# A change to a kernel

A Trainium2 kernel in raw Bass. Each change is traced through the code before it is run; then its result is given, and at the end why.

## The inputs

From the reference program:

~~~python
D_MODEL = 1024
BATCH = 1
SEQ = 512
DEPTH = 1
DEC_BATCH = 8
DEC_SEQ = 4
PAST_LEN = 2048
PAGE_SIZE = 128
SSD_HEADS = 8
SSD_HEAD_DIM = 64
SSD_INNER = SSD_HEADS * SSD_HEAD_DIM
SSD_GROUPS = 2
SSD_STATE = 128
SSD_CONV = 4
SSD_CHUNK = 128
CONV_DIM = SSD_INNER + 2 * SSD_GROUPS * SSD_STATE
ATT_HEADS = 8
ATT_HEAD_DIM = 64
ATT_INNER = ATT_HEADS * ATT_HEAD_DIM
IDX_HEADS = 8
IDX_DIM = 64
TOPK_MAX = 256
Q_BLOCK = 128
N_BUCKETS = 32
MAX_DISTANCE = 128
MEM_TOKENS = 256
MEM_HEADS = 4
MEM_HEAD_DIM = 128
MEM_INNER = MEM_HEADS * MEM_HEAD_DIM
PEER_HEADS = 8
PEER_KEYS = 128
PEER_EXPERTS = PEER_KEYS * PEER_KEYS
PEER_HALF = 128
PEER_QDIM = 2 * PEER_HALF
PEER_TOPK = 16
PEER_BLOCK = 128
MIX_WIDTH = SSD_INNER + ATT_INNER
IN_SPLITS = (SSD_INNER, CONV_DIM, SSD_HEADS, ATT_INNER, ATT_INNER, ATT_INNER, IDX_HEADS * IDX_DIM, IDX_DIM, IDX_HEADS)
IN_COLS = sum(IN_SPLITS)
ALPHA = (2.0 * DEPTH) ** 0.25
BETA = (8.0 * DEPTH) ** -0.25
LN_EPS = 1e-5
~~~

The reference program's inputs, by name, type and shape:

~~~text
x_prompt: float32 [1, 512, 1024]
mem_prompt: float32 [1, 256, 1024]
x_sample: float32 [8, 4, 1024]
cache_k: float32 [161, 128, 8, 64]
cache_v: float32 [161, 128, 8, 64]
cache_kidx: float32 [161, 128, 64]
cache_mem_k: float32 [8, 256, 4, 128]
cache_mem_v: float32 [8, 256, 4, 128]
state_ssm: float32 [8, 8, 64, 128]
state_conv: float32 [8, 3, 1024]
page_table: int32 [8, 16]
w_in: float32 [1024, 3664]
conv_w: float32 [4, 1024]
conv_b: float32 [1024]
dt_bias: float32 [8]
a_log: float32 [8]
d_skip: float32 [8]
ssd_norm_w: float32 [512]
rel_bias: float32 [32, 8]
w_out: float32 [1024, 1024]
ln1_g: float32 [1024]
ln1_b: float32 [1024]
w_cq: float32 [1024, 512]
w_ck: float32 [1024, 512]
w_cv: float32 [1024, 512]
w_co: float32 [512, 1024]
ln2_g: float32 [1024]
ln2_b: float32 [1024]
peer_wq: float32 [1024, 2048]
peer_subkeys: float32 [8, 2, 128, 128]
peer_u: float32 [16384, 1024]
peer_v: float32 [16384, 1024]
ln3_g: float32 [1024]
ln3_b: float32 [1024]
~~~

## The kernel

This version passes the check below. Parts that the changes do not touch are left out, as marked.

~~~python
import itertools
from contextlib import ExitStack
import numpy as np
import concourse.bass as bass
from concourse import mybir
F32 = mybir.dt.float32
F32R = mybir.dt.float32r
I32 = mybir.dt.int32
U32 = mybir.dt.uint32
ALU = mybir.AluOpType
ACT = mybir.ActivationFunctionType
AX_X = mybir.AxisListType.X
P = 128
D = 1024
KD = D // P
# ... lines 16 to 29 left out
PH, NKEYS, TOPK = 8, 128, 16
# ... lines 31 to 51 left out
def cols(t):
    return slice(t * P, t * P + rows(t))
# ... lines 54 to 59 left out
    def __call__(self, ins, sem=None):
        sem = self.own if sem is None else sem
        self.count_up(ins, sem)
        self.eng.wait_ge(sem, self.count[id(sem)])
class Ctx:
# ... lines 65 to 71 left out
    def keep(self, stack, name, shape, side="left"):
        return stack.enter_context(self.nc.sbuf_tensor(name, shape, F32, side=side))
    def sem(self, name, software_dma=False):
        s = self.nc.alloc_semaphore(name)
        if not software_dma:
            self.sems.append(s)
        return s
# ... lines 79 to 105 left out
def load_kidx(c, eng, first, end, arrived):
    for n in range(first, min(end, NB * NPAGE)):
        b, j = n // NPAGE, n % NPAGE
        half = slice(HD * (b % 2), HD * (b % 2) + HD)
# ... lines 110 to 112 left out
def stage_front(c):
# ... lines 114 to 116 left out
    with ExitStack() as es:
        def sb(name, shape, dt=F32):
            return es.enter_context(nc.sbuf_tensor(name, shape, dt))
# ... lines 120 to 195 left out
        with nc.Block() as block:
# ... lines 197 to 251 left out
            def _(pe):
# ... lines 253 to 395 left out
                def token_scores(t):
                    nk = (t + 1) * P
                    for h in range(H):
                        n, half = t * H + h, slice(HD * (h % 2), HD * (h % 2) + HD)
# ... lines 400 to 612 left out
            def _(dve):
# ... lines 614 to 669 left out
                for t in range(NTILE):
# ... lines 671 to 684 left out
                    link(V.tensor_tensor(dte[0:n, :], last_[0:n, :], acum[0:n, :], ALU.subtract))
                    for q in range(2):
                        link(V.tensor_tensor(seg[0:n, 4 * q:4 * q + 4, 0:n],
                                             bank[2 + q][0:n, 0:4 * n].rearrange("p (h i) -> p h i", h=4),
                                             acum[0:n, 4 * q:4 * q + 4].unsqueeze(2).to_broadcast([n, 4, n]),
                                             ALU.subtract))
# ... lines 691 to 807 left out
def stage_attention(c):
# ... lines 809 to 820 left out
    with ExitStack() as es:
        def sb(name, shape, dt=F32):
            return es.enter_context(nc.sbuf_tensor(name, shape, dt))
# ... lines 824 to 872 left out
        def unit(kind, i, b):
# ... lines 874 to 892 left out
        with nc.Block() as block:
# ... lines 894 to 905 left out
            def _(pe):
                def qk(t, h):
                    n, half, nk = t * H + h, slice(HD * (h % 2), HD * (h % 2) + HD), (t + 1) * P
# ... lines 909 to 985 left out
                def k_step(i):
# ... lines 987 to 998 left out
                    for b in range(HB):
                        pe.wait_ge(*arrived(unit(0, i, b)))
                    for k in range(4):
                        for b in range(HB):
                            kk = slot(unit(0, i, b)).rearrange("p (j k n) -> p k j n", j=UP, k=4)
# ... lines 1004 to 1049 left out
                def v_step(i):
# ... lines 1051 to 1053 left out
                    for b in range(HB):
                        pe.wait_ge(*arrived(unit(1, i, b)))
                    for j in range(UP):
                        for b in range(HB):
                            ins = nc.tensor.matmul(bank[7 - g][b * HT:(b + 1) * HT, :],
                                                   PTS[:, q * UP + j, b * HT:(b + 1) * HT],
                                                   slot(unit(1, i, b))[:, j * 512:(j + 1) * 512],
# ... lines 1061 to 1200 left out
            def _(dve):
# ... lines 1202 to 1280 left out
                def sample_threshold():
# ... lines 1282 to 1286 left out
                    while d:
# ... lines 1288 to 1342 left out
def layer_norm(c, link, r, mv, n, gb, out, pre, sqrt_done, count, done):
# ... lines 1344 to 1350 left out
    link(V.scalar_tensor_tensor(r[0:n, :], r[0:n, :], mv[0:n, 12:13], gb[0:n, 0], ALU.subtract, ALU.mult))
# ... lines 1352 to 1354 left out
def stage_mix_memory(c):
# ... lines 1356 to 1358 left out
    with ExitStack() as es:
        def sb(name, shape, dt=F32):
            return es.enter_context(nc.sbuf_tensor(name, shape, dt))
# ... lines 1362 to 1389 left out
        with nc.Block() as block:
# ... lines 1391 to 1683 left out
            def _(dve):
                V = nc.vector
                link = Link(dve, d_own)
                def norm1(i):
# ... lines 1688 to 1690 left out
                    for half in range(2):
                        cs = slice(half * 512, (half + 1) * 512)
# ... lines 1693 to 1697 left out
                def norm2(i):
                    n = rows(i)
                    dve.wait_ge(s["co_mm"], i + 1)
                    for half in range(2):
                        cs = slice(half * 512, (half + 1) * 512)
# ... lines 1703 to 1746 left out
class Router:
    def __init__(self, c, dve, link):
        self.c, self.V, self.link = c, c.nc.vector, link
    def top16(self, val, idx, x):
        V, link = self.V, self.link
        link(V.max(val[:, 0:8], x))
        link(V.max_index(idx[:, 0:8], val[:, 0:8], x))
        link(V.match_replace(x, val[:, 0:8], x, PICKED))
        link(V.max(val[:, 8:16], x))
        link(V.max_index(idx[:, 8:16], val[:, 8:16], x))
    def part(self, x, found, head, res, part):
        V, link, b = self.V, self.link, self.c.route
        i16, gi = found
        i = head % BATCH
        if part == 0:
            self.top16(b.v16[:, 0], i16[:, i, 0], x[:, 0:NKEYS])
        elif part == 1:
            self.top16(b.v16[:, 1], i16[:, i, 1], x[:, NKEYS:2 * NKEYS])
            link(V.tensor_tensor(b.cand[:].rearrange("p (a b) -> p a b", a=TOPK),
                                 b.v16[:, 0].unsqueeze(2).to_broadcast([P, TOPK, TOPK]),
                                 b.v16[:, 1].unsqueeze(1).to_broadcast([P, TOPK, TOPK]), ALU.add))
        else:
            self.top16(res[:, 2, head * TOPK:(head + 1) * TOPK], gi[:, i], b.cand[:])
    def head(self, x, found, head, res):
        for part in range(3):
            self.part(x, found, head, res, part)
    def convert(self, found, n):
        V, link, b = self.V, self.link, self.c.route
        i16, gi = found
        link(V.tensor_scalar(b.ab[:, 0:n, 0], gi[:, 0:n], 4, None, ALU.logical_shift_right))
        link(V.tensor_scalar(b.ab[:, 0:n, 1], gi[:, 0:n], TOPK - 1, None, ALU.bitwise_and))
        link(V.tensor_copy(b.abf[:, 0:n], b.ab[:, 0:n]))
        link(V.tensor_copy(b.i16f[:, 0:n], i16[:, 0:n]))
    def pick(self, head, res):
        V, link, b, i = self.V, self.link, self.c.route, head % BATCH
        link(V.tensor_tensor(b.eq[:].rearrange("p q s n -> p (q s) n"),
                             b.abf[:, i].rearrange("p q s -> p (q s)").unsqueeze(2).to_broadcast([P, 2 * TOPK, TOPK]),
                             self.c.iota[:, 0:TOPK].unsqueeze(1).to_broadcast([P, 2 * TOPK, TOPK]), ALU.is_equal))
        link(V.tensor_tensor(b.eq[:], b.eq[:], b.i16f[:, i].unsqueeze(2).to_broadcast([P, 2, TOPK, TOPK]), ALU.mult))
        link(V.reduce_sum(res[:, 0:2, head * TOPK:(head + 1) * TOPK], b.eq[:], AX_X))
    def rows_of(self, res, first, n, out):
        V, link, b, s = self.V, self.link, self.c.route, slice(first, first + n)
        link(V.scalar_tensor_tensor(b.idf[:, 0:n], res[:, 1, s], float(NKEYS), res[:, 0, s], ALU.mult, ALU.add))
        src = b.idf[:, 0:n]
        link(V.tensor_copy(out, src.rearrange("p (g s) -> p g s", s=GS) if n == 64 else src), self.c.ids_ready)
class RouteBuffers:
    def __init__(self, c, stack):
        def sb(name, shape, dt=F32):
            return stack.enter_context(c.nc.sbuf_tensor(name, shape, dt))
        self.v16, self.cand = sb("v16", [P, 2, TOPK]), sb("cand", [P, TOPK * TOPK])
        self.first, self.second, self.sample = ((sb("i16_" + n, [P, k, 2, TOPK], U32), sb("gi_" + n, [P, k, TOPK], U32))
                                                for n, k in (("first", BATCH), ("second", BATCH), ("sample", 2)))
        self.ab, self.abf = sb("ab", [P, BATCH, 2, TOPK], U32), sb("abf", [P, BATCH, 2, TOPK])
        self.i16f, self.eq = sb("i16f", [P, BATCH, 2, TOPK]), sb("eq", [P, 2, TOPK, TOPK])
        self.res = c.vecs[:, 0:3 * PH * TOPK].rearrange("p (q n) -> p q n", q=3)
        self.idf = c.vecs[:, 3 * PH * TOPK:3 * PH * TOPK + 64]
        self.SS = sb("S_sample", [P, 2, 2 * NKEYS])
BATCH = 4
ROUTED = 7
GS = 4
NG = NKEYS // GS
GR = GS + 1
def score_programs(c, room):
    nc, A, bank = c.nc, c.A, c.bank
    NJ = 2 * PH
    RING = WQ_RING
    S, hH, hL = c.S, c.hH, c.hL
    sizes = (RING * KD * P, NJ * NKEYS, 2 * NT, 2 * ROUTED * NKEYS)
    ends = list(itertools.accumulate(sizes))
    part = [room[:, end - n:end] for n, end in zip(sizes, ends)]
    wq = c.wq
    sk = part[1].rearrange("p (j n) -> p j n", j=NJ)
    qp = part[2].rearrange("p (i n) -> p i n", i=2)
    S0 = part[3]
    SS = c.route.SS
    sk_in, q_mm, q_ev = c.sem("sk_in"), c.sem("rq_mm"), c.sem("rq_ev")
    wq_in = c.wq_in
    s_mm, s_ev = c.sem("rs_mm"), c.sem("rs_ev")
    h_split, d_own = c.sem("h_split"), c.sem("score_dve")
    u, uH, uL = c.u, c.uH, c.uL
# ... lines 1827 to 1835 stand in the diff
                sp.wait_ge(q_mm, j - RING + 1)
                sp.dma_start(wq[:, j % RING], A["wq_blk"][j]).then_inc(wq_in[j % RING], 16)
            if j == 1:
                sp.dma_start(sk[:], A["subkeysT"]).then_inc(sk_in, 16)
        for q in range(1, 4):
            sp.dma_start(c.h[q * NS:(q + 1) * NS, STILE], c.h[0:NS, STILE]).then_inc(c.h_rep, 16)
        for n in range(RAW):
            sp.dma_start(u[:, n], A["uT"][n]).then_inc(c.u_in[n], 16)
    def pe_scores(pe):
        def scores(j):
            pe.wait_ge(q_ev, j + 1)
            if j == 0:
                pe.wait_ge(sk_in, 16)
            if j >= 2:
                pe.wait_ge(s_ev, 2 * (j - 1))
            quarter = slice(j // 2 % 4 * NS, (j // 2 % 4 + 1) * NS)
            for t in range(NTILE):
                dst = bank[4 + j % 2][:, t * P:(t + 1) * P] if t < STILE else bank[6 + j % 2][quarter, 0:P]
                ins = nc.tensor.matmul(dst, qp[:, j % 2, cols(t)], sk[:, j], start=True, stop=True)
            ins.then_inc(s_mm, 1)
        for j in range(NJ):
            pe.wait_ge(wq_in[j % RING], 16 * (j // RING + 1))
            if j >= 2:
                pe.wait_ge(q_ev, j - 1)
            for q in range(1 if j < EARLY_Q else 0, 2):
                for k in range(KD):
                    ins = nc.tensor.matmul(c.pair(j % 2)[:, q], wq[:, j % RING, k],
                                           c.hT[:, k, q * HALF:(q + 1) * HALF],
                                           start=k == 0, stop=k == KD - 1)
            ins.then_inc(q_mm, 1)
            if j:
                scores(j - 1)
        scores(NJ - 1)
    def act_scores(act):
        def scores(j):
            act.wait_ge(s_mm, j + 1)
            if j == 2 * ROUTED:
                act.wait_ge(h_split, 2 * KD)
            quarter = slice(j // 2 % 4 * NS, (j // 2 % 4 + 1) * NS)
            dst, i = (S0, j) if j < 2 * ROUTED else (c.S0_last, j - 2 * ROUTED)
            nc.scalar.activation(dst[:, i * NKEYS:(i + 1) * NKEYS], bank[4 + j % 2][:, 0:P], ACT.Copy)
            nc.scalar.activation(SS[quarter, j // 8, (j % 2) * NKEYS:(j % 2 + 1) * NKEYS],
                                 bank[6 + j % 2][quarter, 0:P], ACT.Copy).then_inc(s_ev, 1)
            nc.scalar.activation(S[:, :, j * NKEYS:(j + 1) * NKEYS],
                                 bank[4 + j % 2][:, P:STILE * P].rearrange("p (t n) -> p t n", t=STILE - 1),
                                 ACT.Copy).then_inc(s_ev, 1)
        for j in range(NJ):
            act.wait_ge(q_mm, j + 1)
            if j >= 2:
                act.wait_ge(s_mm, j - 1)
            nc.scalar.activation(qp[:, j % 2].rearrange("p (c t) -> p c t", c=2), c.pair(j % 2),
                                 ACT.Copy).then_inc(q_ev, 1)
            if j:
                scores(j - 1)
        for n in range(AHEAD):
            act.wait_ge(c.u_in[n], 16)
            nc.scalar.activation(uH[:, n], u[:, n], ACT.Copy).then_inc(c.u_hi, 1)
        scores(NJ - 1)
    def dve_scores(dve):
        V = nc.vector
        for k in range(KD):
            V.tensor_copy(hH[:, k], c.hT[:, k, P:SEQ]).then_inc(h_split, 1)
            dve.wait_ge(h_split, 2 * k + 1)
            V.tensor_tensor(hL[:, k], c.hT[:, k, P:SEQ], hH[:, k].bitcast(F32), ALU.subtract).then_inc(h_split, 1)
        dve.wait_ge(h_split, 2 * KD)
        b = c.route
        router = Router(c, dve, Link(dve, d_own))
        for h in range(ROUTED):
            dve.wait_ge(s_ev, 4 * (h + 1))
            keys = slice(h * 2 * NKEYS, (h + 1) * 2 * NKEYS)
            router.head(S0[:, keys], b.first, h, c.res0)
            router.head(S[:, 0, keys], b.second, h, b.res)
            if h == BATCH - 1:
                router.convert(b.first, BATCH)
                for i in range(BATCH):
                    router.pick(i, c.res0)
                router.rows_of(c.res0, 0, 64, c.ids[:, 0:NG // 2, 0:GS])
                router.convert(b.second, BATCH)
                for i in range(BATCH):
# ... lines 1915 to 1920 stand in the diff
ND = SEQ - P
GCOL = GS * ND
UNIT = 4
U_STEP = 4
TSTEP = P // (UNIT * U_STEP)
LEAD = 4
STEP_COLS = ((2, 1) * 4, (5, 5, 5, 5, 5, 5, 4, 4), (5,) * 8, (4, 3) * 4)
# ... lines 1928 to 1933 stand in the diff
RB = 3
# ... lines 1935 to 1941 stand in the diff
NDOT = NG * GR
def at(r, step, base):
    return base if r is None else r * step + base
def dot_at(k):
    return (k // GS, k % GS) if k < NG * GS else (k - NG * GS, GS)
def gather_u(c, pool, k):
    g, s = dot_at(k)
    pool.wait_ge(c.ids_ready, 1 + min(k // 64, 2))
    if k >= RG:
        pool.wait_ge(c.dot_done, k - RG + 1)
# ... lines 1952 to 1962 stand in the diff
    with ExitStack() as es:
        def sb(name, shape, dt=F32):
            return es.enter_context(nc.sbuf_tensor(name, shape, dt))
        u, uH, uL = c.u, c.uH, c.uL
        u_in, u_hi, u_split = c.u_in, c.u_hi, c.u_split
        a = c.acts
        slot_ij = c.bcol[:].rearrange("p b n -> p (b n)").rearrange("p (u q t) -> p u q t", u=PUNIT, q=2)
        slot_g = [c.tri, c.low]
        b = c.route
# ... lines 1972 to 1978 stand in the diff
            "g_pre", "g_exp", "res", "res_mm", "slots"))
        BUNIT = TB // UNIT
        NUNIT = ND // UNIT
        pool_scores, sp_scores, pe_scores, act_scores, dve_scores = score_programs(
            c, c.G[:])
        column = [bank[i] for i in (0, 1, 6, 7)]
        def gates_of(p):
            return c.res0[:, 2] if p == 0 else b.res[:, 2] if p < STILE else c.resS[:, 2]
        def steps(columns, dot, tile_pre, gates_out, tile_gates, slots_in, unit, route, flush):
            n = k = 0
            for n in range(LEAD):
                columns(n)
            n = LEAD
            for p in range(STILE):
                for st in range(TSTEP):
                    nc_, nd = STEP_COLS[p][st], STEP_DOTS[p][st]
                    routed, gates = st == (0 if p else 5), st == (0 if p else 7)
                    if routed:
                        tile_pre(p)
                    for i in range(max(U_STEP, nc_, nd)):
                        if i < nc_:
                            columns(n)
                            n += 1
                        if i < nd:
                            dot(k)
                            k += 1
                        if routed and i == 0:
                            gates_out(p)
                        if gates and i == 1:
                            tile_gates(p)
                        if st == 0 and i == 4 and p:
                            slots_in(p)
                        if st and i < U_STEP:
                            if p:
                                unit(p, st, i)
                            route(p, st, i)
                    if st == 0:
                        for i in range(U_STEP):
                            route(p, st, i)
                        for i in range(U_STEP if p else 0):
                            unit(p, st, i)
            tile_pre(STILE)
            for i, more in enumerate(TAIL_DOTS):
                columns(n)
                n += 1
                for _ in range(more):
                    dot(k)
                    k += 1
                flush(i)
                if i == 0:
                    gates_out(STILE)
                if i == 1:
                    tile_gates(STILE)
            assert n == NKEYS and k == NDOT
        def unit_of(p, st, i):
            return ((p - 1) * TSTEP + st) * U_STEP + i
        def nothing(*_):
            return None
        with nc.Block() as block:
            @block.sync
            def _(sp):
                sp_scores(sp)
                def columns(n):
                    if n >= RAW:
                        sp.wait_ge(u_split, n - RAW + 1)
                        sp.dma_start(u[:, n % RAW], A["uT"][n]).then_inc(u_in[n % RAW], 16)
                steps(columns, *[nothing] * 8)
                sp.wait_ge(res_ready, STILE)
                for j in range(2):
                    sp.dma_start(c.v_raw[j], A["v_rows"][j]).then_inc(c.v_in[j], 16)
                for i in range(2):
                    sp.wait_ge(G_stored[i], 16 * STORES * (NTB // 2))
                for i in range(RA):
                    sp.wait_ge(a_stored[i], 16 * len(range(i, GS, RA)))
                sp.dma_start(c.G_group[0], A["gates"][0]).then_inc(c.G_in[0], 16)
                sp.dma_start(c.a_group[0], A["acts"][0:GS].rearrange("j p t -> p j t")).then_inc(c.G_in[0], 16)
# ... lines 2055 to 2069 stand in the diff
                def high_u(n):
                    act.wait_ge(u_in[n % RAW], 16 * (n // RAW) + 16)
                    if n >= RU:
                        act.wait_ge(u_mm, n - RU + 1)
                    nc.scalar.activation(uH[:, n % RU], u[:, n % RAW], ACT.Copy).then_inc(u_hi, 1)
                def columns(n):
                    if n + AHEAD < NKEYS:
                        high_u(n + AHEAD)
                    act.wait_ge(u_mm, n + 1)
                    if n >= RA:
                        act.wait_ge(a_stored[n % RA], 16 * (n // RA))
                    nc.scalar.activation(a[:, n % RA], column[n % 4][:, 0:ND], ACT.Gelu_apprx_tanh).then_inc(u_act, 1)
                    act.wait_ge(u_act, n + 1)
                    act.dma_start(A["acts"][n], a[:, n % RA]).then_inc(a_stored[n % RA], 16)
                def gates_out(p):
                    act.wait_ge(g_pre, p + 1)
                    nc.scalar.activation(gates_of(p), gates_of(p), ACT.Exp).then_inc(g_exp, 1)
                def slots_in(p):
                    act.wait_ge(res_mm, p)
                    nc.scalar.activation(slot_g[0][:], bank[5][:, 2 * P:3 * P], ACT.Copy)
                    nc.scalar.activation(slot_g[1][:], bank[5][:, 2 * P:3 * P], ACT.Copy, scale=-1.0)
                    nc.scalar.activation(slot_ij.rearrange("p u q t -> p q u t"),
                                         bank[5][:, 0:2 * P].rearrange("p (q u t) -> p q u t", q=2, t=UNIT),
                                         ACT.Copy).then_inc(slots_ready, 1)
                def evict(n):
                    act.wait_ge(g_mm, n + 1)
                    blk, j = n // BUNIT, n % BUNIT
                    if j == 0 and blk >= 2:
                        act.wait_ge(G_stored[blk % 2], 16 * STORES * (blk // 2))
                    nc.scalar.activation(G[:, blk % 2, :, j * UNIT:(j + 1) * UNIT],
                                         bank[2 + n % RB].rearrange("p (j t) -> p j t", t=UNIT),
                                         ACT.Copy).then_inc(g_ev, 1)
                def store(blk, i):
                    if i == 0:
                        act.wait_ge(g_ev, (blk + 1) * BUNIT)
                    part = slice(i * (NG // STORES), (i + 1) * (NG // STORES))
                    act.dma_start(A["gates"][part, :, blk * (GS * TB):(blk + 1) * (GS * TB)].rearrange("g p n -> p g n"),
                                  G[:, blk % 2].rearrange("p (g j) t -> p g (j t)", j=GS)[:, part]
                                  ).then_inc(G_stored[blk % 2], 16)
                def gate(p, n):
                    k, h = n % PUNIT, n % RH
                    act.wait_ge(slots_ready, p)
                    if n >= RH:
                        act.wait_ge(g_mm, n - RH + 1)
                    for q in range(BY_DVE, UNIT):
                        ins = nc.scalar.activation(hot[:, h, UNIT + q], c.iota[:], ACT.Abs,
                                                   bias=slot_ij[:, k, 1, q:q + 1], scale=-1.0)
                    ins.then_inc(distance, 1)
                    act.wait_ge(hot_ready, n + 1)
                    for q in range(BY_DVE):
                        nc.scalar.activation(hot[:, h, UNIT + q], hot[:, h, UNIT + q], ACT.Copy,
                                             scale=slot_g[0][:, k * UNIT + q:k * UNIT + q + 1])
                    act.wait_ge(distance, n + 1)
                    for q in range(BY_DVE, UNIT):
                        m = k * UNIT + q
                        ins = nc.scalar.activation(hot[:, h, UNIT + q], hot[:, h, UNIT + q], ACT.Relu,
                                                   bias=slot_g[0][:, m:m + 1], scale=slot_g[1][:, m:m + 1])
                    ins.then_inc(gated, 1)
                def unit(p, st, i):
                    n = unit_of(p, st, i)
                    j = n % PUNIT
                    if n:
                        evict(n - 1)
                    if n >= BUNIT and n % BUNIT < STORES:
                        store(n // BUNIT - 1, n % BUNIT)
                    for k in range(j + GATE_LEAD if j else 0, min(j + GATE_LEAD + 1, PUNIT)):
                        gate(p, n - j + k)
                def flush(i):
                    if i == 0:
                        evict(NUNIT - 1)
                    if i < STORES:
                        store(NTB - 1, i)
                steps(columns, nothing, nothing, gates_out, nothing, slots_in, unit, nothing, flush)
            @block.vector
            def _(dve):
                dve_scores(dve)
                V = nc.vector
                link = Link(dve, d_own)
                router = Router(c, dve, link)
                def dot(k):
                    g, s = dot_at(k)
                    dve.wait_ge(c.ug_in[k % RG], 16 * (k // RG + 1))
                    if k == NG * GS:
                        dve.wait_ge(c.h_rep, 48)
                    if k:
                        dve.wait_ge(c.dot_done, k)
                    V.tensor_tensor_reduce(out=c.ug[:, k % RG], in0=c.ug[:, k % RG], in1=c.h[:, STILE if s == GS else 0],
                                           scale=1.0, scalar=0.0, op0=ALU.mult, op1=ALU.add,
                                           accum_out=c.dot[:, g, s:s + 1]).then_inc(c.dot_done, 1)
                def tile_pre(p):
                    gm = gates_of(p).rearrange("p (h s) -> p h s", s=TOPK)
                    n = gm.shape[1]
                    link(V.reduce_max(gsum[:, 0:n], gm, AX_X))
                    link(V.tensor_tensor(gm, gm, gsum[:, 0:n].unsqueeze(2).to_broadcast([P, n, TOPK]),
                                         ALU.subtract), g_pre)
                def tile_gates(p):
                    gm = gates_of(p).rearrange("p (h s) -> p h s", s=TOPK)
                    n = gm.shape[1]
                    dve.wait_ge(g_exp, p + 1)
                    link(V.reduce_sum(gsum[:, 0:n], gm, AX_X))
                    link(V.reciprocal(gsum[:, 0:n], gsum[:, 0:n]))
                    link(V.tensor_tensor(gm, gm, gsum[:, 0:n].unsqueeze(2).to_broadcast([P, n, TOPK]),
                                         ALU.mult), res_ready)
                def unit(p, st, i):
                    n = unit_of(p, st, i)
                    j = n % PUNIT
                    if j == 0:
                        dve.wait_ge(slots_ready, p)
                    if n >= RH:
                        dve.wait_ge(g_mm, n - RH + 1)
                    made = UNIT + BY_DVE
                    V.tensor_tensor(hot[:, n % RH, 0:made], c.iota[:].unsqueeze(1).to_broadcast([P, made, P]),
                                    slot_ij[:, j].rearrange("p q t -> p (q t)")[:, 0:made].unsqueeze(2)
                                    .to_broadcast([P, made, P]), ALU.is_equal).then_inc(hot_ready, 1)
                def scores_of(t, h):
                    return c.S0_last if t == 0 else S[:, t - 1, h * 2 * NKEYS:(h + 1) * 2 * NKEYS]
                def rest_of_first(i):
                    if i < 3:
                        router.part(scores_of(0, ROUTED), b.first, ROUTED, c.res0, i)
                    elif i == 3:
                        router.convert(b.first, BATCH)
                    elif i < 8:
                        router.pick(i, c.res0)
                    else:
                        router.rows_of(c.res0, 64, 64, c.ids[:, NG // 2:NG, 0:GS])
                def rest_of_second(i):
                    if i < 3:
                        router.part(scores_of(1, ROUTED), b.second, ROUTED, b.res, i)
                    elif i == 3:
                        router.convert(b.second, BATCH)
                    else:
                        router.pick(i, b.res)
                def rest_of_sample(i):
                    if i < 3:
                        router.part(b.SS[:, 1], b.sample, 1, c.resS, i)
                    elif i == 3:
                        router.convert(b.sample, 2)
                    elif i < 6:
                        router.pick(i - 4, c.resS)
                    elif i == 6:
                        router.rows_of(c.resS, 0, 2 * TOPK, c.ids[:, :, GS])
                def route(p, st, i):
                    if p == 0:
                        slot = st * U_STEP + i
                        for k in range(slot * 17 // 32, (slot + 1) * 17 // 32):
                            rest_of_first(k) if k < 9 else rest_of_second(k - 9)
                    elif p == STILE - 1:
                        rest_of_sample(st * U_STEP + i)
                    else:
                        if st == 0 and i == 2:
                            dve.wait_ge(res_mm, p)
# ... lines 2221 to 2253 stand in the diff
            def _(pe):
                pe_scores(pe)
                def columns(n):
                    pe.wait_ge(u_split, n + 1)
                    if n >= 4:
                        pe.wait_ge(u_act, n - 3)
                    parts = [(w, x, d) for d in range(KD) for w, x in ((uH, hH), (uH, hL), (uL, hH))]
                    for m, (w, x, d) in enumerate(parts):
                        ins = nc.tensor.matmul(column[n % 4][:, 0:ND], w[:, n % RU, d], x[:, d], start=m == 0,
                                               stop=m == len(parts) - 1)
                    ins.then_inc(u_mm, 1)
                def slots_in(p):
                    pe.wait_ge(res_ready, p + 1)
                    for q in range(3):
                        ins = nc.tensor.transpose(bank[5][:, q * P:(q + 1) * P], b.res[:, q], c.ident[:])
                    ins.then_inc(res_mm, 1)
                def unit(p, st, i):
                    n = unit_of(p, st, i)
                    pe.wait_ge(gated, n + 1)
                    if n >= RB:
                        pe.wait_ge(g_ev, n - RB + 1)
                    for q in range(UNIT):
                        ins = nc.tensor.matmul(bank[2 + n % RB].rearrange("p (j t) -> p t j", t=UNIT)[:, q],
                                               hot[:, n % RH, q], hot[:, n % RH, UNIT + q], start=True, stop=True)
                    ins.then_inc(g_mm, 1)
                steps(columns, nothing, nothing, nothing, nothing, slots_in, unit, nothing, nothing)
FINAL = (0, 1, STILE, 2, 3)
def stage_experts(c):
    nc, A, bank = c.nc, c.A, c.bank
    with ExitStack() as es:
        def sb(name, shape, dt=F32):
            return es.enter_context(nc.sbuf_tensor(name, shape, dt))
        vH, vL = sb("vH", [P, GS, D], F32R), sb("vL", [P, GS, D], F32R)
        v_rest, G_rest, a_rest = sb("v_rest", [P, GS - 2, D]), sb("G_rest", [P, GCOL]), sb("a_rest", [P, GS, ND])
        v = c.v_raw + [v_rest[:, j] for j in range(GS - 2)]
        G, a = [c.G_group[0], G_rest[:]], [c.a_group[0], a_rest[:]]
        wf = sb("wf", [P, 2, ND])
        wH, wL = sb("wH", [P, GS, ND], F32R), sb("wL", [P, GS, ND], F32R)
        vg = sb("v_gather", [P, GR, D])
        idx = sb("idx_now", [P, 2, GR], U32)
        gact, gw, wnow = sb("gather_act", [P, NG, GR]), sb("gather_w", [P, NG, GR]), sb("w_now", [P, 2, GR])
        y0, yS = sb("y_first", [P, D]), sb("y_sample", [P, D])
        resid, out = sb("resid3", [P, D]), sb("yout", [P, NTILE, D])
        st, gb = sb("mv3", [P, 16]), sb("ln3", [P, 2, D])
        fin = {n: c.sem("fin_" + n) for n in ("gb", "tile", "sample", "pre", "sqrt", "out", "store")}
        f_own = c.sem("fin_dve")
        d_own = c.sem("exp_dve")
        v_in, G_in = c.v_in, c.G_in
        vg_in = [c.sem(f"vg_in{s}", True) for s in range(GR)]
        w_done, v_split, w_full, w_hi = c.sem("w_done"), c.sem("v_split"), c.sem("w_full"), c.sem("w_hi")
        v_hi, v_mm = c.sem("v_hi"), c.sem("v_mm")
        idx_now, idx_seen = c.sem("idx_now"), c.sem("idx_seen")
        gelu_done, acc0, accS, w_taken = c.sem("gelu_done"), c.sem("acc_first"), c.sem("acc_sample"), c.sem("w_taken")
        g_own = c.sem("gather_w")
        def loop(eng, body):
            body(None, 0)
            body(None, 1)
            with eng.Fori(0, NG // 2 - 2) as r:
                for p in range(2):
                    body(r, 2 + p)
            body(None, NG - 2)
            body(None, NG - 1)
        with nc.Block() as block:
            @block.sync
            def _(sp):
                for j in range(2, GS):
                    sp.dma_start(v[j], A["v_rows"][j]).then_inc(v_in[j], 16)
                for i in range(RA):
                    sp.wait_ge(c.a_stored[i], 16 * len(range(i, NKEYS, RA)))
                def body(r, b):
                    if r is None and b == 0:
                        return
                    g, p = at(r, 2, b), b % 2
                    sp.wait_ge(w_done, g * GS + GS)
                    sp.dma_start(G[p], A["gates"][g] if r is None else
                                 A["gates"][bass.ds(g, 1)].rearrange("a p n -> p (a n)")).then_inc(G_in[p], 16)
                    src = A["acts"][g * GS:(g + 1) * GS] if r is None else A["acts"][bass.ds(g * GS, GS)]
                    sp.dma_start(a[p], src.rearrange("j p t -> p j t")).then_inc(G_in[p], 16)
                    for j in range(GS):
                        n = g * GS + j
# ... lines 2334 to 2375 left out
            def _(act):
                def body(r, b):
                    g = at(r, 2, b)
                    for j in range(GS):
# ... lines 2380 to 2383 left out
                        if r is None and (b, j) == (0, 0):
                            nc.scalar.activation(gact[:], c.dot[:], ACT.Gelu_apprx_tanh).then_inc(gelu_done, 1)
# ... lines 2386 to 2393 left out
            def _(dve):
# ... lines 2395 to 2415 left out
                def split(r, b, j):
                    n = at(r, 2, b) * GS + j
                    dve.wait_ge(v_hi, n + 1)
                    V.tensor_tensor(vL[:, j], v[j], vH[:, j].bitcast(F32), ALU.subtract).then_inc(v_split, 1)
                    dve.wait_ge(w_hi, n + 1)
                    V.tensor_tensor(wL[:, j], wf[:, j % 2], wH[:, j].bitcast(F32), ALU.subtract).then_inc(w_done, 1)
# ... lines 2422 to 2451 left out
                for i, t in enumerate(FINAL):
# ... lines 2453 to 2459 left out
                    for q in range(2):
                        cs = slice(q * 512, (q + 1) * 512)
# ... lines 2462 to 2466 left out
            def _(pe):
                pe.sem_inc(v_mm, GS)
                def products(n, j, t):
                    for q in range(2):
                        for m, (w, x) in enumerate(((wH, vH), (wL, vH), (wH, vL))):
                            ins = nc.tensor.matmul(
                                bank[2 * t + q], w[:, j, t * P:(t + 1) * P], x[:, j, q * 512:(q + 1) * 512],
                                start=n == 0 and m == 0, stop=n == NKEYS - 1 and m == 2)
                    return ins
                def body(r, b):
                    g = at(r, 2, b)
                    if r is None and g == NG - 1:
                        pe.wait_ge(w_done, NKEYS + 2 * GS)
                        pe.wait_ge(v_split, NKEYS + GS)
# ... lines 2481 to 2500 left out
def build(nc, A, upto=99, dump=None):
    c = Ctx(nc, A)
    with c.stack, ExitStack() as right:
# ... lines 2504 to 2552 left out
        c.ids, c.dot = c.stack.enter_context(nc.sbuf_tensor("gather_ids", [P, NG, GR], U32)), c.keep(c.stack, "dots", [P, NG, GR])
# ... lines 2554 to 2556 left out
        c.S = c.keep(c.stack, "S", [P, STILE - 1, 2 * PH * NKEYS])
# ... lines 2558 to 2561 left out
        c.u_in, c.a_stored = [c.sem(f"u_in{i}") for i in range(RAW)], [c.sem(f"a_stored{i}") for i in range(RA)]
        c.u_hi, c.u_split = c.sem("u_hi"), c.sem("u_split")
        with ExitStack() as routed:
            c.route = RouteBuffers(c, routed)
            c.hH = routed.enter_context(nc.sbuf_tensor("hH", [P, KD, ND], F32R))
            c.hL = routed.enter_context(nc.sbuf_tensor("hL", [P, KD, ND], F32R))
            c.S0_last = c.hT[:].rearrange("p k n -> p (k n)")[:, KD * NT - 2 * NKEYS:KD * NT]
            c.ug = c.keep(routed, "u_gather", [P, RG, D])
            c.ug_in = [c.sem(f"ug_in{i}", True) for i in range(RG)]
            c.u = c.keep(routed, "u_raw", [P, RAW, KD, P])
            c.uH, c.uL = (routed.enter_context(nc.sbuf_tensor(n, [P, RU, KD, P], F32R)) for n in ("uH", "uL"))
# ... lines 2573 to 2629 left out
def layouts(x):
# ... lines 2631 to 2640 left out
    out = {
# ... lines 2642 to 2668 left out
        "subkeysT": x["peer_subkeys"].reshape(2 * PH, NKEYS, P).transpose(2, 0, 1),
        "uT": x["peer_u"].reshape(NKEYS, NKEYS, KD, P).transpose(1, 3, 2, 0),
        "u_rows": x["peer_u"].reshape(NKEYS, NKEYS, D).transpose(1, 0, 2),
        "v_rows": x["peer_v"].reshape(NKEYS, NKEYS, D).transpose(1, 0, 2),
# ... lines 2673 to 2686 left out
def kernel(**inputs):
# ... lines 2688 to 2697 left out
    A["acts"] = nc.dram_tensor("activation_table", [NKEYS, P, ND], F32, kind="Internal").ap()
# ... lines 2699 to 2701 left out
~~~

## The check

Each version is built for the chip and then run in the instruction-level simulator with its race detector on. The run must end, and the outputs must be finite and agree with the reference within bounds. A version can fail by a data race, a semaphore race, a deadlock, NaN or inf, wrong values, a read of memory that it has not written, or a refusal by the build. The simulator fills memory that was never written with NaN and refuses most reads of bytes that still belong to an earlier tile. The race detector takes semaphore waits and drains, with what follows from them, as order. Queue order serves between TensorE's matmuls and transposes, except in the row-tile case below; on another engine it does not order a compute instruction's write after an earlier compute instruction's read, whatever the distance. It also counts as data races, when nothing orders them, two engines on one PSUM bank and 32-partition quadrant, reads included; two matmuls from different row tiles of one tiling mode into one bank and quadrant; and two Pool instructions in which different Q7 cores both read or both write the same 16 partitions, the cores being counted from each operand's start partition. A wait on an engine's compute instruction covers its earlier compute instructions. Most reads of SBUF or PSUM bytes last written under another tensor's name are refused, padding included.

## Change 1, to the kernel above

~~~diff
--- before.py
+++ after.py
@@ -1827,9 +1827,6 @@
     def pool_scores(pool):
         for k in range(2):
             gather_u(c, pool, k)
-        for n in range(AHEAD):
-            pool.wait_ge(c.u_hi, n + 1)
-            low_u(c, n)
     def sp_scores(sp):
         for j in range(NJ):
             if j >= RING:
@@ -1915,6 +1912,8 @@
                     router.pick(i, b.res)
                 router.head(SS[:, 0], b.sample, 0, c.resS)
         dve.wait_ge(s_ev, 4 * PH)
+        for n in range(LOW_AHEAD):
+            low_u(c, dve, n)
     return pool_scores, sp_scores, pe_scores, act_scores, dve_scores
 TB = 32
 NTB = (SEQ - P) // TB
@@ -1928,6 +1927,7 @@
 STEP_DOTS = ((1, 1, 1, 0, 0, 2, 2, 2), (6,) * 7 + (5,), (7, 6, 6, 6) * 2, (6,) * 8)
 TAIL_DOTS = (2, 1, 1, 1, 1, 0)
 RAW = 3
+LOW_AHEAD = 1
 RU = 4
 AHEAD = 3
 RH = 4
@@ -1935,7 +1935,6 @@
 RG = 5
 PUNIT = P // UNIT
 GATE_LEAD = 2
-DOT_LAG = 6
 RA = 3
 BY_DVE = UNIT // 2
 STORES = 4
@@ -1952,11 +1951,12 @@
     c.nc.gpsimd.indirect_dma_start(c.ug[:, k % RG], None, c.A["u_rows"].rearrange("j i d -> (j i) d"),
                                    bass.IndirectOffsetOnAxis(ap=c.ids[:, g, s:s + 1], axis=0)
                                    ).then_inc(c.ug_in[k % RG], 16)
-def low_u(c, n):
-    for d in (slice(0, KD // 2), slice(KD // 2, KD)):
-        ins = c.nc.gpsimd.tensor_tensor(c.uL[:, n % RU, d], c.u[:, n % RAW, d],
-                                        c.uH[:, n % RU, d].bitcast(F32), ALU.subtract)
-    ins.then_inc(c.u_split, 1)
+def low_u(c, dve, n):
+    dve.wait_ge(c.u_hi, n + 1)
+    if n >= RU:
+        dve.wait_ge(c.u_mm, n - RU + 1)
+    c.nc.vector.tensor_tensor(c.uL[:, n % RU], c.u[:, n % RAW], c.uH[:, n % RU].bitcast(F32),
+                              ALU.subtract).then_inc(c.u_split, 1)
 def stage_activate(c):
     nc, A, bank = c.nc, c.A, c.bank
     S, hH, hL = c.S, c.hH, c.hL
@@ -1972,7 +1972,8 @@
         gsum = sb("gsum", [P, PH])
         hot = c.hT[:].rearrange("p k n -> p (k n)")[:, 0:RH * 2 * UNIT * P].rearrange("p (r t n) -> p r t n", r=RH, n=P)
         G = c.G[:].rearrange("p (a j t) -> p a j t", a=2, t=TB)
-        u_mm, u_act, g_mm, g_ev = (c.sem(n) for n in ("u_mm", "u_act", "g_mm", "g_ev"))
+        c.u_mm, u_act, g_mm, g_ev = (c.sem(n) for n in ("u_mm", "u_act", "g_mm", "g_ev"))
+        u_mm = c.u_mm
         a_stored, G_stored = c.a_stored, [c.sem(f"G_stored{i}") for i in range(2)]
         d_own, hot_ready, gated, distance = c.sem("act_dve"), c.sem("hot_ready"), c.sem("hot_gated"), c.sem("hot_distance")
         g_pre, g_exp, res_ready, res_mm, slots_ready = (c.sem("r_" + n) for n in (
@@ -2055,15 +2056,8 @@
             @block.gpsimd
             def _(pool):
                 pool_scores(pool)
-                def columns(n):
-                    n += AHEAD
-                    if n < NKEYS:
-                        pool.wait_ge(u_hi, n + 1)
-                        low_u(c, n)
-                def dot(k):
-                    if k + 2 < NDOT:
-                        gather_u(c, pool, k + 2)
-                steps(columns, dot, *[nothing] * 7)
+                for k in range(2, NDOT):
+                    gather_u(c, pool, k)
             @block.scalar
             def _(act):
                 act_scores(act)
@@ -2221,33 +2215,18 @@
                         if i < 3:
                             router.part(scores_of(p + 1, st), b.first, st, b.res, i)
                         elif st % BATCH == BATCH - 1:
-                            spare_dot()
                             router.convert(b.first, BATCH)
                             if st == PH - 1:
                                 for h in range(BATCH, PH):
-                                    spare_dot()
                                     router.pick(h, b.res)
-                                spare_dot()
                         elif st >= BATCH:
                             router.pick(st - BATCH, b.res)
                         if st == PH - 1 and i == 2:
                             router.pick(BATCH - 1, b.res)
-                places = dots = 0
-                def next_dot():
-                    nonlocal dots
-                    dot(dots)
-                    dots += 1
-                def spare_dot():
-                    if dots < places - 1:
-                        next_dot()
-                def dots_late(k):
-                    nonlocal places
-                    places = k + 1
-                    while dots + DOT_LAG <= k:
-                        next_dot()
-                steps(nothing, dots_late, tile_pre, nothing, tile_gates, nothing, unit, route, nothing)
-                while dots < NDOT:
-                    next_dot()
+                def columns(n):
+                    if n + LOW_AHEAD < NKEYS:
+                        low_u(c, dve, n + LOW_AHEAD)
+                steps(columns, dot, tile_pre, nothing, tile_gates, nothing, unit, route, nothing)
                 dve.wait_ge(c.dot_done, NDOT)
                 dve.wait_ge(res_ready, STILE + 1)
             @block.tensor
~~~

### Trace

1. The diff, hunk by hunk.
   - `pool_scores` loses its `AHEAD` trips of `low_u`. Touches `uL`, `u_hi`, `u_split`.
   - `dve_scores` ends with `low_u(c, dve, n)` for `LOW_AHEAD` = 1 trip.
   - `LOW_AHEAD = 1` added; `DOT_LAG` removed.
   - `low_u` becomes one Vector `tensor_tensor` over a whole slot, with waits on `c.u_hi` and, from n = 4, on `c.u_mm`.
   - `c.u_mm` becomes an attribute, with `u_mm` as alias.
   - The Pool program becomes a plain loop of `gather_u` for k = 2..159.
   - The Vector program drops the late-dot helpers, runs `dot` in place, and gets `columns(n)`, which calls `low_u(n + 1)`.

2. Operands and names. `c.nc.vector.tensor_tensor(c.uL[...], c.u[...], c.uH[...].bitcast(F32), ALU.subtract)` has SBUF inputs and an SBUF F32R output, all from partition 0. That is the shape of `wL`'s split in `stage_experts`. Both inputs start in one quadrant, so the hang of differing start quadrants in the Trainium skill's VectorE page does not arise. `c.u_mm` is assigned before the `score_programs` call, and `LOW_AHEAD` is read only at call time. Closed.

3. Is slot reuse ordered? With RAW = 3, SP loads column n after `u_split >= n - 2`, so `low_u(n - 3)` is complete. That instruction waited `u_hi >= n - 2`, so the Activation read of the same raw slot is complete as well. `uL[:, n % 4]` is rewritten after `u_mm >= n - 3`, so matmul group n - 4 is complete, and that group had waited `u_split >= n - 3`, which covers the earlier Vector write. `high_u(n)` overwrites `uH[:, n % 4]` after the same `u_mm` value, which covers the old `low_u` read. No race here.

4. Gathers. `gather_u(k)` waits `dot_done >= k - 4`, and `dot(k - 5)` had waited for its own slot's `ug_in`, so each `ug_in` semaphore has one DMA in flight. That agrees with the Trainium skill's DMA page, one semaphore per in-flight slot. Ids: k = 64 needs `ids_ready` 2, given by `rest_of_first(8)` in p = 0, where only 9 dots run. k = 128 needs 3, given by `rest_of_sample(6)` at p = 3, st = 1, i = 2. Dots before p = 3 are 9 + 47 + 50 = 106, so dot 128 is the 23rd of p = 3, in st = 3. Total 9 + 47 + 50 + 48 + 6 = 160 = `NDOT`. Pool cannot be stuck on ids that Vector has yet to reach behind a dot.

5. Start-up. Activation runs three high parts before `scores(15)`, so `u_hi` = 3 does not depend on Vector's new work. Vector waits `s_ev >= 32`, then runs `low_u(0)`. Its LEAD columns run `low_u(1)` to `low_u(4)`. `low_u(4)` needs `u_hi` 5, from Activation's `columns(1)`, and `u_mm` 1. `high_u(4)` needs the load of column 4, which needs `u_split` 2, already given by `low_u(1)`. The chain advances.

6. The steady rule. Activation's `columns(n)` issues `high_u(n + 3)`; after it `u_hi` reaches n + 4. Vector's `columns(m)` runs `low_u(m + 1)`, which waits `u_hi >= m + 2`, so it needs Activation to have reached `columns(m - 2)`. Vector may therefore run at most two columns ahead of Activation. Does Activation ever need Vector further ahead than that?

7. Activation's need. `unit` calls `gate(p, n - j + k)` for k from `j + GATE_LEAD`; for j from 1 to 29 that is one gate, for unit n + 2. Inside it, `act.wait_ge(hot_ready, n + 1)` (n being the gate's number) needs Vector's `unit` n. In p = 0 there are no units. Between units i and i + 2 of one step there are two columns, which just fits. The boundary between steps holds more when `nc_` is 5, since i = 4 has a column and no unit.

8. Numbers at that boundary. LEAD gives columns 0..3; p = 0 gives 12, up to 15. In p = 1, `STEP_COLS[1]` is `(5, 5, 5, 5, 5, 5, 4, 4)`: st = 0 has columns 16..20, with units 0..3 after them. There unit 0 opens gates 0..2 and unit 3 opens gate 5. Gate 5 needs Vector's unit 5 at st = 1, i = 1, behind `columns(22)`, so `low_u(23)` and `u_hi` 24, which Activation gave at `columns(20)`. It passes.
   st = 1 has columns 21, 22, 23, 24 at i = 0..3, each followed by units 4..7, and column 25 at i = 4. st = 2 begins column 26, unit 8, column 27, unit 9.

9. Activation at st = 1, i = 3: `columns(24)` has issued `high_u(27)`, so `u_hi` = 28. `unit` 7 then has j = 7 and range(9, 10), so it runs `gate(1, 9)`, which waits `hot_ready >= 10`. Its preceding `g_mm >= 6` wait needs only gated unit 5 and can be met.

10. Vector, from unit 7: `columns(25)` runs `low_u(26)`, needing 27. `columns(26)` runs `low_u(27)`, needing 28, met. Unit 8 brings `hot_ready` to 9. Then st = 2, i = 1 calls `columns(27)` before `unit`: `low_u(28)` executes `dve.wait_ge(c.u_hi, 29)`. The 29th increment is `high_u(28)`, in Activation's `columns(25)`, which stands after `unit` 7. Activation waits for the tenth `hot_ready`, Vector's unit 9, which stands after that wait. The cycle is closed.

11. Could another engine break it? Only Activation increments `u_hi` in these lines, and only Vector increments `hot_ready`. In the removed design Pool held the `u_hi` waits, so Vector reached unit 9 without them. Both blocked waits are in-order in their own streams.

12. Earlier cross-waits at p = 1, st = 0: `tile_gates(1)` follows Vector's `columns(17)`, which needs `u_hi` 19; Activation's `gates_out(1)` follows `columns(16)`, with 20. `slots_in(1)` then follows column 20 on PE and Activation. None blocks before step 10.

13. Weighing: no race or illegal operand appeared, and the memory reuse is well ordered. The circular wait between `hot_ready >= 10` and `u_hi >= 29` depends on program order alone, so it occurs on every schedule. The forecast is a deadlock in p = 1, at the boundary from st = 1 to st = 2.

Verdict before the run: it deadlocks (chance of passing: 3 in 100).

### Result

The version deadlocked.

~~~text
DeadlockException: Deadlock detected!
simulate(): machine quiescent with 9 timeline(s) still parked — deadlock:
  Core 0: DVE waits for ACT, ACT waits for DVE.
  The program has branches, so an instruction said to be still to come may never run.
  Core 0: DVE is stuck at I-15453 (EventSemaphore, just before kernel.py:1958): u_hi (Sem138) is 27 and must be >= 28. ACT I-12543 (Activation, kernel.py:2068) would add 1, but comes 5 instructions after I-12536, where ACT is stuck; 100 more instructions would add to it.
  Core 0: ACT is stuck at I-12536 (Activation, kernel.py:2114): hot_ready (Sem152) is 8 and must be >= 9. DVE I-15459 (TensorTensor, kernel.py:2175) would add 1, but comes 5 instructions after I-15453, where DVE is stuck; 87 more instructions would add to it.
  Core 0: PL is stuck at I-11461 (RegisterMove, just before kernel.py:1951): dot_done (Sem120) is 21 and must be >= 22. DVE I-23737 (ISA, kernel.py:2150) would add 1, but comes 4 instructions after I-15453, where DVE is stuck; 138 more instructions would add to it.
  Core 0: PE is stuck at I-18150 (EventSemaphore, just before kernel.py:2255): hot_gated (Sem153) is 8 and must be >= 9. ACT I-12540 (Activation, kernel.py:2119) would add 1, but comes 3 instructions after I-12536, where ACT is stuck; 87 more instructions would add to it.
  Core 0: SP is 
~~~

## Trying a fix

Step 10 found this cycle, one gate late. ACT's `unit` 6, after `columns(23)`, leaves `u_hi` 27 and waits in `gate(1, 8)` for `hot_ready` 9. DVE's `unit` 8 follows `columns(26)`, whose `low_u(27)` needs 28. The three-column gap needs a shorter `LOW_AHEAD`; `GATE_LEAD` stays.

~~~diff
--- before.py
+++ after.py
@@ -1928,5 +1928,5 @@
 TAIL_DOTS = (2, 1, 1, 1, 1, 0)
 RAW = 3
-LOW_AHEAD = 1
+LOW_AHEAD = 0
 RU = 4
 AHEAD = 3
~~~

Vector's `columns(m)` now needs only `u_hi >= m + 1`, given by Activation's `columns(m - 3)`, so three columns between units n and n + 2 fit: `columns(26)` needs 27 and `columns(27)` needs 28. No printed boundary inside a tile has a larger gap, and the gates stop at `PUNIT`, so none is opened ahead across a tile boundary. `low_u` still runs 128 times. Activation's `columns(n)` now needs Vector's `columns(n)`, whose waits lie earlier. Slot waits are unchanged; the zero margin and left-out lines are the remaining risk. Chance of passing: 88 in 100.

The patched version passed the check.

The pass confirms that the build, values and simulated order hold with `LOW_AHEAD = 0`; the patched version was not run on a chip. It cures the cycle, with no column to spare. The cause's "needs a shorter `LOW_AHEAD`" is too strong: by the printed counts `GATE_LEAD = 1` would also fit, untested. Given up are Vector's one-column lead and the `low_u` call in `dve_scores`, now a loop of zero trips.

## Why change 1 failed

The rule comes from the code: each engine executes its stream in order, so Vector's lead over Activation must cover the most columns between units n and n + 2 of one tile, since no gate is opened ahead across a tile boundary. Before the change Pool held the `u_hi` waits, so none stood in Vector's stream in front of its units. A chip would hang too: the wait cycle is in the program itself, and the Trainium skill's page on debugging hangs lists unsatisfiable semaphore waits as a cause.

The trace in hindsight. Steps 6 and 7 decided it: the two-column allowance against the extra column at i = 4. The cycle's mechanism is right, but it was placed one unit late.

Step 9 is false: "`columns(24)` has issued `high_u(27)`, so `u_hi` = 28". Activation is already held in `unit` 6. Step 10 is false where it says "`low_u(27)`, needing 28, met"; that is the wait that blocks. Its later states, "Unit 8 brings `hot_ready` to 9" and "Activation waits for the tenth `hot_ready`", are false too, since neither is reached. Step 13 is false in its values, "`hot_ready >= 10` and `u_hi >= 29`", though the boundary from st = 1 to st = 2 is right. Step 8 tested gate 5 but not gate 8.

The Pool's `dot_done` 21 agrees with 9 + 6 + 6 dots. The patched version showed no second fault behind the cycle.

To carry over. When work with a wait moves into another engine's in-order stream, count, within steps and across their boundaries, how far that stream must run ahead to serve the other engine's look-ahead waits, and test each look-ahead unit in order, since the first one that fails is the one that blocks.
